# A change to a kernel

A Trainium2 kernel in Tile. Each change is traced through the code before it is run; then its result is given, and at the end why.

## The inputs

From the reference program:

~~~python
D_MODEL = 1024
BATCH = 1
SEQ = 512
DEPTH = 1
HGRN_KDIM = 128
HGRN_VDIM = 128
HGRN_HEADS = D_MODEL // HGRN_KDIM
HGRN_WIDTH = HGRN_HEADS * HGRN_KDIM
GLA_CHUNK = 64
SG_CHUNK = 128
SG_GROUP_CH = 128
SG_GROUPS = D_MODEL // SG_GROUP_CH
SG_WIDTH = SG_GROUPS * SG_GROUP_CH
IN_SPLITS = (HGRN_WIDTH, HGRN_WIDTH, HGRN_WIDTH, HGRN_WIDTH, HGRN_WIDTH,
             SG_WIDTH, SG_WIDTH, SG_WIDTH, D_MODEL, D_MODEL)
IN_WIDTH = 5 * HGRN_WIDTH + 3 * SG_WIDTH + 2 * D_MODEL
RMS_EPS = 1e-6
LN_EPS = 1e-5
LB_FLOOR = 1e-20
CHUNK = 64
MIX_WIDTH = D_MODEL
POOL_WIDTH = MIX_WIDTH // 2
POOL_WINDOWS = (2, 4, 8, 16)
POOL_GROUP = POOL_WIDTH // len(POOL_WINDOWS)
ATTN_HEADS = 8
HEAD_DIM = (MIX_WIDTH - POOL_WIDTH) // ATTN_HEADS
ATTN_WIDTH = ATTN_HEADS * HEAD_DIM
IDX_HEADS = 8
IDX_DIM = 64
TOPK_MAX = 256
Q_BLOCK = 128
ROPE_THETA = 10000.0
MEM_TOKENS = 256
MEM_HEADS = 4
MEM_HEAD_DIM = 128
MEM_WIDTH = MEM_HEADS * MEM_HEAD_DIM
N_GROUPS = 4
EXPERTS_PER_GROUP = 8
def setup_inputs(seed=0):
    out = dict(first_inputs(seed))
    for name, value in second_inputs(seed + 1).items():
        if name != "x":
            out[name + "_2"] = value
    return out
def setup_inputs(seed=0):
    import zlib
    import numpy as np
    out = dict(_drawn_inputs(seed))
    spreads = {}
    factors = {'ln_b': 3.783,
     'q_norm_2': 5.612,
     'k_norm_2': 4.76,
     'idx_k_norm_2': 3.475,
     'xattn_norm_2': 5.247,
     'mem_norm_2': 4.311,
     'xattn_q_norm_2': 5.267,
     'xattn_k_norm_2': 7.776,
     'router_group_b_2': 19.16,
     'router_expert_b_2': 35.247,
     'ffn_norm_2': 8.0}
    for name, (base, spread) in spreads.items():
        noise = np.random.default_rng([zlib.crc32(name.encode()), seed]).standard_normal(out[name].shape)
        drawn = base * np.exp(spread * noise) if base else spread * noise
        out[name] = __import__('jax').numpy.asarray(drawn.astype(out[name].dtype))
    for name, factor in factors.items():
        out[name] = (out[name] * factor).astype(out[name].dtype)
    return out
~~~

## The kernel

This version passes the check below. Parts that the changes do not touch are left out, as marked.

~~~python
import concourse.bass as bass
import concourse.tile as tile
from concourse import mybir
F32 = mybir.dt.float32
F32R = mybir.dt.float32r
BF = mybir.dt.bfloat16
I32 = mybir.dt.int32
U8 = mybir.dt.uint8
AF = mybir.ActivationFunctionType
OP = mybir.AluOpType
AX = mybir.AxisListType
PSUM = bass.MemoryType.PSUM
DRAM = bass.MemoryType.DRAM
S = 512
D = 1024
NEG = -3.0e38
GONE = -3.3e38
NOTOK = 1024.0
def host_consts():
    import numpy as np
    c = {}
    p = np.arange(128)
# ... lines 23 to 35 left out
    cnt = np.zeros((4, 16), np.float32)
    for g, w in enumerate((2, 4, 8, 16)):
        cnt[g] = 1.0 / np.minimum(np.arange(1, 17), w)
# ... lines 39 to 42 left out
def ap_of(t, off, dims):
    return bass.AP(tensor=t.tensor, offset=t.offset + off, ap=[t.ap[0]] + [list(d) for d in dims])
def body(tc, I, out, dbg=None, upto=99):
    with tc.tile_pool(name="sb", bufs=1) as sb, tc.tile_pool(name="ps", bufs=2, space=PSUM) as ps, \
            tc.tile_pool(name="dr", bufs=1, space=DRAM) as dr:
        program(tc, I, out, sb, ps, dr, dbg, upto)
def program(tc, I, out, sb, ps, dr, dbg, upto):
    nc = tc.nc
    def dump(name, ap):
        if dbg is not None and name in dbg:
            nc.sync.dma_start(dbg[name], ap)
    def c1(shape, name, dt=F32):
        return sb.tile(shape, dt, name=name)
    def a16(name, dt=F32, shape=(128, 8, 512)):
        return sb.tile(list(shape), dt, name=name, tag="a16", bufs=6)
    def w2(name, shape=(128, 512), dt=F32, bufs=4):
        return sb.tile(list(shape), dt, name=name, tag="s2", bufs=bufs)
    def s4(name, shape=(128, 2, 512), dt=F32):
        return sb.tile(list(shape), dt, name=name, tag="s4", bufs=8)
    def row_bc(ap1, n, name, tag="s4", bufs=8, q=None):
        t = sb.tile([128, n], F32, name=name, tag=tag, bufs=bufs)
        (q or nc.scalar).dma_start(t, bass.AP(tensor=ap1.tensor, offset=ap1.offset, ap=[[0, 128], [1, n]]))
        return t
    def col(ap1, k, name, tag=None, q=None):
        t = sb.tile([128, k], F32, name=name, tag=tag or name, bufs=6 if tag else 1)
        (q or nc.scalar).dma_start(t, bass.AP(tensor=ap1.tensor, offset=ap1.offset, ap=[[1, 128], [128, k]]))
        return t
# ... lines 70 to 74 left out
    def load_x(i):
        xt = s4(f"x{i}", (128, D))
        nc.sync.dma_start(xt, I["x"][0, i * 128:(i + 1) * 128, :])
        xts.append(xt)
# ... lines 79 to 85 left out
    pend = []
    def flush(keep=0):
        while len(pend) > keep:
            pend.pop(0)()
    def rstd_of(ss, n, k, eps, name):
        r = sb.tile([128, k], F32, name=name, tag="rstd", bufs=6)
        nc.gpsimd.tensor_scalar(r, ss, 1.0 / n, eps, OP.mult, OP.add)
        nc.gpsimd.tensor_tensor(r, r, mhalf[:, :k], OP.pow)
        return r
    def split(src, hi, lo, gain=None, eng=None):
        if gain is None:
            nc.scalar.activation(hi, src, AF.Copy)
            (eng or nc.vector).tensor_tensor(lo, src, hi.bitcast(F32), OP.subtract)
        else:
            nc.scalar.activation(hi, src, AF.Copy, scale=gain)
            nc.vector.scalar_tensor_tensor(lo, src, gain, hi.bitcast(F32), OP.mult, OP.subtract)
    def load_w(src, c0, n, name, kb=8, dst=None, eng=None):
        ncol = src.shape[1]
        if dst is None:
            w = sb.tile([128, 2, kb, n], F32R, name=name, tag="w16", bufs=2)
            dst = (w[:, 0], w[:, 1])
        hi, lo = dst
        k2 = kb // 2
        for b in range(2):
            raw = sb.tile([128, k2, n], F32, name=f"{name}_r{b}", tag="wr", bufs=2)
            nc.sync.dma_start(raw, bass.AP(tensor=src.tensor, offset=src.offset + c0 + b * k2 * 128 * ncol,
                                           ap=[[ncol, 128], [128 * ncol, k2], [1, n]]))
            split(raw, hi[:, b * k2:(b + 1) * k2], lo[:, b * k2:(b + 1) * k2], eng=eng)
        return hi, lo
    def mm3(o, ah, al, bh, bl, first=True, last=True):
        nc.tensor.matmul(o, ah, bh, start=first, stop=False)
        nc.tensor.matmul(o, ah, bl, start=False, stop=False)
        nc.tensor.matmul(o, al, bh, start=False, stop=last)
    def pmm(name):
        return ps.tile([128, 512], F32, name=name, tag="mm", bufs=3)
    def psm(name):
        return ps.tile([128, 512], F32, name=name, tag="sm", bufs=3)
    def ptp(name):
        return ps.tile([128, 512], F32, name=name, tag="tp", bufs=2)
    def proj_T(o, w, c0, act, kb=8, m=128):
        for k in range(kb):
            mm3(o, w[0][:, k, c0:c0 + m], w[1][:, k, c0:c0 + m], act[0][:, k, :], act[1][:, k, :],
                k == 0, k == kb - 1)
    def proj_tok(o, act, i, w, c0, n, ks, kw=None, first=True, last=True):
        kw = ks if kw is None else kw
        for j, (k, k2) in enumerate(zip(ks, kw)):
            mm3(o, act[0][:, k, i * 128:(i + 1) * 128], act[1][:, k, i * 128:(i + 1) * 128],
                w[0][:, k2, c0:c0 + n], w[1][:, k2, c0:c0 + n],
                first and j == 0, last and j == len(ks) - 1)
    def to_T(src, i, dst, nk=8):
        for k0 in range(0, nk, 4):
            p = ptp(f"tp_{dst[0].tensor.name}_{i}_{k0}")
            for k in range(4):
                nc.tensor.transpose(p[:, k * 128:(k + 1) * 128], src[:, (k0 + k) * 128:(k0 + k + 1) * 128], ident)
            pv = p.rearrange("p (k t) -> p k t", k=4)
            split(pv, dst[0][:, k0:k0 + 4, i * 128:(i + 1) * 128], dst[1][:, k0:k0 + 4, i * 128:(i + 1) * 128])
    def sumsq(src, name):
        scr = w2(name + "_s", (128, D), BF)
        ss = sb.tile([128, 1], F32, name=name + "_q", tag="ss", bufs=4)
        nc.scalar.activation(scr, src, AF.Square, accum_out=ss)
        return ss
    def norm_tile(dst, src, wb, name, eps=1e-6):
        r = rstd_of(sumsq(src, name), D, 1, eps, name + "_r")
        nc.vector.scalar_tensor_tensor(dst, src, r, wb, OP.mult, OP.mult)
    def e8(name, shape, dt=F32):
        return sb.tile(list(shape), dt, name=name, tag="e8", bufs=3)
# ... lines 152 to 176 left out
    cmask = sb.tile([128, 6, 64], U8, name="cmask", tag="cm", bufs=1)
# ... lines 178 to 181 left out
    V = a16("V", F32, (128, 4, 1024))
    y = V
    st = {}
    def gla_proj(h):
        hp, j = divmod(h, 2)
        c0 = h * 128
        if j == 0:
# ... lines 189 to 198 left out
            for jj in range(2):
                G = a16(f"G{h + jj}", F32, (128, 8, 512))
                T = e8(f"T{h + jj}", (128, 2048))
# ... lines 202 to 222 left out
    def gla_gate(hp):
        wg = load_w(w_in, 4 * D + hp * 256, 256, f"wga{hp}")
        gate = s4(f"gate{hp}", (128, 4, 256))
        for ip in range(2):
            p = pmm(f"pg{hp}_{ip}")
            for ii in range(2):
                proj_tok(p[:, ii * 256:(ii + 1) * 256], hT, 2 * ip + ii, wg, 0, 256, range(8))
            gv = gate[:, 2 * ip:2 * ip + 2, :]
            pv = p.rearrange("p (i c) -> p i c", i=2)
            nc.scalar.activation(gv, pv, AF.Sigmoid)
            nc.vector.tensor_tensor(gv, gv, pv, OP.mult)
        st["gate", hp] = gate
    def gla_scores(h):
# ... lines 236 to 249 left out
        def blocks(kt, qt, name, other=0):
            p = psm(name)
            for c in range(4):
                for j in range(2):
                    k0, q0 = c * 128 + j * 64, c * 128 + (j ^ other) * 64
                    nc.tensor.matmul(p[64 * j:64 * j + 64, c * 64:c * 64 + 64], kt[:, k0:k0 + 64], qt[:, q0:q0 + 64],
                                     start=True, stop=True)
            return p[:, 0:256].rearrange("p (c t) -> p c t", c=4)
        def put(src, other, copy):
            for j in range(2):
                js = slice(64 * j, 64 * j + 64)
                copy(ap_of(G[js], 2048 + (j ^ other) * 64, [[128, 4], [1, 64]]), src[js])
# ... lines 262 to 264 left out
        B = w2(f"B{h}", (128, 4, 64))
        nc.scalar.activation(B, pl, AF.Copy)
        def widen(m):
            nb = 256 // m
            a, sa = toff[m]
            nc.vector.tensor_tensor(
                ap_of(G, 0, [[512, 2], [2 * m, nb], [1, m]]), ap_of(G, 0, [[512, 2], [2 * m, nb], [1, m]]),
                ap_of(T, a + 1, [[sa, 2], [2, nb], [0, m]]), OP.mult)
            nc.vector.tensor_tensor(
                ap_of(G, 1024 + m, [[512, 2], [2 * m, nb], [1, m]]),
                ap_of(G, 1024 + m, [[512, 2], [2 * m, nb], [1, m]]),
                ap_of(T, a + sa, [[-sa, 2], [2, nb], [0, m]]), OP.mult)
# ... lines 277 to 313 left out
    def gla_out(h):
# ... lines 315 to 328 left out
        ss = sb.tile([128, 4], F32, name=f"oss{h}", tag="ss4", bufs=2)
# ... lines 330 to 336 left out
    def sg_input():
# ... lines 338 to 349 left out
        for i in range(4):
            bst = sb.tile([128, 2, 6], F32, name=f"bst{i}", tag="bst", bufs=2)
# ... lines 352 to 390 left out
    wsT = sb.tile([128, 8, 128], F32, name="wsT", tag="s4", bufs=8)
# ... lines 392 to 420 left out
    yd = dr.tile([2 * S, D], F32, name="yd")
    zero = s4("zero", (128, D))
    nc.gpsimd.memset(zero, 0.0)
    nc.scalar.dma_start(yd.rearrange("(i p) d -> p i d", p=128), ap_of(zero, 0, [[0, 8], [1, D]]))
    SC = float(128 ** -0.5)
    mmT = a16("mmT", F32R, (128, 2, 8, 256))
    mw = row_bc(I["mem_norm_2"], D, "mw")
    for i in range(2):
        xt = s4(f"mem{i}", (128, D))
        nc.sync.dma_start(xt, I["mem_2"][0, i * 128:(i + 1) * 128, :])
        norm_tile(xt, xt, mw, f"nm_{i}")
        pend.append(lambda i=i, xt=xt: to_T(xt, i, (mmT[:, 0], mmT[:, 1])))
    gq = col(I["xattn_q_norm_2"], 1, "gqx", "rstd")
    gk = col(I["xattn_k_norm_2"], 1, "gkx", "rstd")
    nc.vector.tensor_tensor(gq, gq, gk, OP.mult)
    nc.vector.tensor_scalar(gq, gq, SC, None, OP.mult)
    ctok = sb.tile([128, 4], F32, name="ctok", tag="rstd", bufs=6)
    nc.scalar.dma_start(ctok, I["c_tok"])
    rbf = sb.tile([128, 3, 128], BF, name="rbf", tag="cm", bufs=1)
    trib, oneb = rbf[:, 0], rbf[:, 1]
    mh = rbf[:, 2].rearrange("p (i e) -> p i e", i=4)
    nc.vector.tensor_scalar(trib, iota, ctok[:, 0:1], None, OP.is_gt)
    nc.gpsimd.memset(oneb, 1.0)
    tk = c1([128, 8], "tk")
    nc.vector.tensor_scalar(tk[:, 0:4], ctok, -NOTOK, None, OP.add)
# ... lines 446 to 449 left out
    def head_norm(p, name, nh, hd):
        t = s4(name)
        nc.scalar.activation(t[:, 0, :], p, AF.Square)
        ss = sb.tile([128, nh], F32, name=name + "_q", tag="ss8", bufs=4)
        nc.vector.tensor_reduce(ss, t[:, 0, :].rearrange("p (h v) -> p h v", h=nh), AX.X, OP.add)
        r = rstd_of(ss, hd, nh, 1e-6, name + "_r")
        nc.vector.tensor_tensor(t[:, 1, :].rearrange("p (h v) -> p h v", h=nh),
                                p.rearrange("p (h v) -> p h v", h=nh), ap_of(r, 0, [[1, nh], [0, hd]]), OP.mult)
        return t
    def kv_unit(c):
        w = load_w(I["xattn_wkv_2"][0], c * 256, 256, f"wkv{c}")
        p = pmm(f"pkv{c}")
        for i in range(2):
            proj_tok(p[:, i * 256:(i + 1) * 256], (mmT[:, 0], mmT[:, 1]), i, w, 0, 256, range(8))
        if c >= 2:
            nc.scalar.activation(vm[:, :, (c - 2) * 256:(c - 1) * 256], p.rearrange("p (i c) -> p i c", i=2),
                                 AF.Copy)
            return
        kn = head_norm(p, f"km{c}", 4, 128)[:, 1, :]
        def turn():
            tp = ptp(f"tkm{c}")
            for h in range(2):
                for i in range(2):
                    nc.tensor.transpose(tp[:, h * 256 + i * 128:h * 256 + i * 128 + 128],
                                        kn[:, i * 256 + h * 128:i * 256 + h * 128 + 128], ident)
            nc.scalar.activation(kmT[:, 2 * c:2 * c + 2, :], tp.rearrange("p (h m) -> p h m", h=2), AF.Copy,
                                 scale=gq[:, 0:1])
        pend.append(turn)
    for c in range(4):
        wm = load_w(w_in, 9 * D + c * 256, 256, f"wmb{c}")
        wb = load_w(I["w_proj_b"][0], c * 256, 256, f"wpb{c}")
        for j in range(2):
            pm_ = pmm(f"pmb{c}_{j}")
            proj_T(pm_, wm, j * 128, hT)
            s = w2(f"smb{c}_{j}")
            nc.scalar.activation(s, pm_, AF.Sigmoid)
            pb = pmm(f"ppb{c}_{j}")
            proj_T(pb, wb, j * 128, yb)
            nc.vector.tensor_tensor(s, pb, s, OP.mult)
            m_ = mg[:, 2 * c + j, :]
            nc.vector.tensor_tensor(m_, m_, s, OP.add)
        flush()
        if c > 0:
            kv_unit(c - 1)
    flush()
    mT = (a16("mT_h", F32R), a16("mT_l", F32R))
    for k in range(8):
        split(mg[:, k, :], mT[0][:, k, :], mT[1][:, k, :])
    kv_unit(3)
    def load_w4(src, name, eng=None):
        ws = [load_w(src, c * 256, 256, f"{name}{c}", eng=eng) for c in range(2)]
        hi, lo = a16(name + "_H", F32R), a16(name + "_L", F32R)
        for c in range(2):
            ws.append(load_w(src, 512 + c * 256, 256, f"{name}{2 + c}",
                             dst=(hi[:, :, c * 256:(c + 1) * 256], lo[:, :, c * 256:(c + 1) * 256]), eng=eng))
        return ws
    def residual(i, c, n, p, xt):
        nc.vector.tensor_tensor(xt[:, c * n:(c + 1) * n], p, xt[:, c * n:(c + 1) * n], OP.add)
    x1d = dr.tile([S, D], F32, name="x1d")
    x2d = dr.tile([S, D], F32, name="x2d")
    h2T = (a16("h2T_h", F32R), a16("h2T_l", F32R))
    fw = row_bc(I["final_norm_w"], D, "fw")
    nw = row_bc(I["mix_norm_2"], D, "mxw")
    wo = load_w4(I["w_out"][0], "wo")
    for ip in range(2):
        xt = [s4(f"xr{2 * ip + ii}", (128, D)) for ii in range(2)]
        for ii in range(2):
            i = 2 * ip + ii
            nc.sync.dma_start(xt[ii], I["x"][0, i * 128:(i + 1) * 128, :])
        for c in range(4):
            p = pmm(f"pwo{c}_{ip}")
            for ii in range(2):
                proj_tok(p[:, ii * 256:(ii + 1) * 256], mT, 2 * ip + ii, wo[c], 0, 256, range(8))
            for ii in range(2):
                residual(2 * ip + ii, c, 256, p[:, ii * 256:(ii + 1) * 256], xt[ii])
        flush()
        for ii in range(2):
            i = 2 * ip + ii
            norm_tile(xt[ii], xt[ii], fw, f"nf_{i}")
            nc.sync.dma_start(x1d[i * 128:(i + 1) * 128, :], xt[ii])
            norm_tile(xt[ii], xt[ii], nw, f"n2_{i}")
            pend.append(lambda i=i, x=xt[ii]: to_T(x, i, h2T))
    if dbg is not None and "x1" in dbg:
        nc.sync.dma_start(dbg["x1"], x1d.rearrange("(i p) d -> p i d", p=128))
    if upto <= 1:
        return
    w_in2 = I["w_in_2"][0]
    ropes = e8("ropes", (128, 4, 2, 4, 64))
    rope, ri, rq, rk = (ropes[:, a] for a in range(4))
    nc.scalar.dma_start(rope, I["c_rope"])
    def rope_gain(ap1, name, t):
        g = row_bc(ap1, 64, name + "_g", tag="s2", bufs=4)
        nc.vector.tensor_tensor(t[:, 0], rope[:, 0], ap_of(g, 0, [[0, 4], [1, 64]]), OP.mult)
        nc.vector.tensor_tensor(t[:, 1, :, 0:32], rope[:, 1, :, 0:32], ap_of(g, 32, [[0, 4], [1, 32]]), OP.mult)
        nc.vector.tensor_tensor(t[:, 1, :, 32:64], rope[:, 1, :, 32:64], ap_of(g, 0, [[0, 4], [1, 32]]), OP.mult)
    rope_gain(I["idx_k_norm_2"], "ri", ri)
    rope_gain(I["k_norm_2"], "rk", rk)
    rope_gain(I["q_norm_2"], "rq", rq)
    def rotate(t, tab, i0, ni, nh, name, outs):
# ... lines 549 to 553 left out
        for a in range(2):
            nc.gpsimd.tensor_tensor(ap_of(t2, a * 32, [[nh * 64, ni], [64, nh], [1, 32]]),
                                    ap_of(x, 32 - a * 32, [[nh * 64, ni], [64, nh], [1, 32]]),
                                    ap_of(tab, 256 + i0 * 64 + a * 32, [[64, ni], [0, nh], [1, 32]]), OP.mult)
        t1v = t1.rearrange("p (i h v) -> p i h v", i=ni, h=nh)
        for o in (outs or [t1v]):
            nc.gpsimd.tensor_tensor(o, t1v, t2.rearrange("p (i h v) -> p i h v", i=ni, h=nh), OP.add)
        return t1
    qk = a16("qk", F32, (128, 2, 4, 512))
# ... lines 563 to 567 left out
    sc1 = sb.tile([128, 256], F32, name="sc1", tag="sc1", bufs=1)
    scs = [None, sc1, ksc[:, 1024:1408], ksc[:, 1408:1920]]
    def load_qk(off, c, name):
        return load_w(w_in2, off + c * 256, 256, f"w{name}{c}")
    def qk_unit(w, c, ip, name, tab, norm, put):
        p = pmm(f"p{name}{c}_{ip}")
        for ii in range(2):
            proj_tok(p[:, ii * 256:(ii + 1) * 256], h2T, 2 * ip + ii, w, 0, 256, range(8))
        if norm:
            x = head_norm(p, f"{name}n{c}_{ip}", 8, 64)
        else:
            x = s4(f"{name}x{c}_{ip}")
            nc.scalar.activation(x[:, 1, :], p, AF.Copy)
        ro = rotate(x, tab, 2 * ip, 2, 4, f"{name}o{c}_{ip}", None)
        def turn():
            tp = ptp(f"t{name}{c}_{ip}")
            for pp in range(2):
                for ii in range(2):
                    nc.tensor.transpose(tp[:, pp * 256 + ii * 128:pp * 256 + ii * 128 + 128],
                                        ro[:, ii * 256 + pp * 128:ii * 256 + pp * 128 + 128], ident)
            put(tp.rearrange("p (a t) -> p a t", a=2), c, ip)
        pend.append(turn)
    def put_qi(tp, c, ip):
        nc.scalar.activation(qiT[:, 2 * c:2 * c + 2, ip * 256:(ip + 1) * 256], tp, AF.Copy)
    def put_k(tp, c, ip):
        nc.scalar.activation(kT[:, 2 * c:2 * c + 2, ip * 256:(ip + 1) * 256], tp, AF.Copy)
    def put_q(tp, c, ip):
        nc.scalar.activation(qT[:, 2 * c:2 * c + 2, ip * 256:(ip + 1) * 256], tp, AF.Copy)
    wqi = [load_qk(2048, c, "qi") for c in range(2)]
    for c in range(2):
        qk_unit(wqi[c], c, 0, "qi", rope, False, put_qi)
    turns = pend[2:]
    del pend[2:]
    flush()
    pend.extend(turns)
    for c in range(2):
        qk_unit(wqi[c], c, 1, "qi", rope, False, put_qi)
        flush(2)
    w = load_w(w_in2, 2560, 72, "wki")
    p = pmm("pki")
    proj_T(p[:72], w, 0, h2T, m=72)
    kw = w2("kwT")
    nc.scalar.activation(kw[:72], p[:72], AF.Copy)
    tp = ptp("tki")
    for i in range(4):
        nc.tensor.transpose(tp[:, i * 72:(i + 1) * 72], kw[:72, i * 128:(i + 1) * 128], ident[:72, :72])
    wi = c1([128, 4, 8], "wi")
    nc.scalar.activation(wi, ap_of(tp, 64, [[72, 4], [1, 8]]), AF.Copy, scale=float(64 ** -0.5 * 8 ** -0.5))
    ki = w2("ki", (128, 4, 64))
    nc.scalar.activation(ki, ap_of(tp, 0, [[72, 4], [1, 64]]), AF.Copy)
    kt = s4("kin", (128, 2, 256))
    kif = ki.rearrange("p a b -> p (a b)")
    nc.scalar.activation(kt[:, 0, :], kif, AF.Square)
    kss = sb.tile([128, 4], F32, name="kss", tag="ss8", bufs=4)
    nc.vector.tensor_reduce(kss, kt[:, 0, :].rearrange("p (h v) -> p h v", h=4), AX.X, OP.add)
    kr = rstd_of(kss, 64, 4, 1e-6, "kr")
    nc.vector.tensor_tensor(kt[:, 1, :].rearrange("p (h v) -> p h v", h=4), ki, ap_of(kr, 0, [[1, 4], [0, 64]]), OP.mult)
    kz = w2("kz", (128, 4, 2, 64))
    rotate(kt, ri, 0, 4, 1, "rki", [kz[:, :, a, None, :] for a in range(2)])
    def turn_kz():
        tp = ptp("tkz")
        for i in range(4):
            nc.tensor.transpose(tp[:, i * 128:(i + 1) * 128], kz[:, i].rearrange("p a c -> p (a c)"), ident)
        nc.scalar.activation(kiT, tp, AF.Copy)
    pend.append(turn_kz)
    bias = [adm] + [None] * 3
    def score(i):
        n = 128 * (i + 1)
        acc = scs[i]
        for h in range(8):
            p = psm(f"ps{i}_{h}")
            hs = slice(64 * (h % 2), 64 * (h % 2) + 64)
            nc.tensor.matmul(p[:, :n], qiT[hs, h // 2, i * 128:(i + 1) * 128], kiT[hs, :n], start=True, stop=True)
            rl = w2(f"rl{i}_{h}")
            nc.scalar.activation(rl[:, :n], p[:, :n], AF.Relu)
            if h == 0:
                nc.vector.tensor_scalar(acc, rl[:, :n], wi[:, i, 0:1], 0.0, OP.mult, OP.add)
            else:
                nc.vector.scalar_tensor_tensor(acc, rl[:, :n], wi[:, i, h:h + 1], acc, OP.mult, OP.add)
        nc.vector.tensor_tensor(acc[:, n - 128:n], acc[:, n - 128:n], adm, OP.add)
        bias[i] = acc
    def topk(i):
        acc = bias[i]
        for rd in range(16):
            m8 = sb.tile([128, 8], F32, name=f"m8_{i}_{rd}", tag="m8", bufs=6)
            nc.vector.max(m8, acc)
            nc.vector.match_replace(acc, m8, acc, NEG)
        nc.vector.tensor_scalar(acc, acc, NEG, -1e30, OP.is_gt, OP.mult)
    wk = load_qk(1024, 0, "k")
    qk_unit(wk, 0, 0, "k", rk, True, put_k)
    flush(2)
    qk_unit(wk, 0, 1, "k", rk, True, put_k)
    flush(2)
    wk = load_qk(1024, 1, "k")
    for ip in range(2):
        qk_unit(wk, 1, ip, "k", rk, True, put_k)
        flush(1)
        score(1 + ip)
    pcat = a16("pcat", F32R, (128, 2, 4, 512))
    cnt = c1([128, 4, 16], "cnt")
    nc.sync.dma_start(cnt, bass.AP(tensor=I["c_cnt"].tensor, offset=0, ap=[[0, 128], [16, 4], [1, 16]]))
    psc = col(I["pool_scale_2"], 4, "psc", q=nc.sync)
    pw = w2("pw", (128, 4, 128))
    nc.scalar.dma_start(pw, I["pool_w_2"][0].rearrange("g c d -> c g d"))
    pool_in = []
    def pool_unit(c):
        w = load_w(w_in2, c * 256, 256, f"wpu{c}", eng=nc.gpsimd)
        for j in range(2):
            g = 2 * c + j
            p = pmm(f"ppu{g}")
            proj_T(p, w, j * 128, h2T)
            ub = s4(f"pool{g}")
            cs, mx, win = ub[:, 0, :], ub[:, 1, :], 2 << g
            u = w2(f"poolu{g}")
            nc.scalar.activation(u, p, AF.Copy)
            nc.vector.tensor_tensor_scan(cs, u, u, 0.0, OP.add, OP.bypass)
            nc.gpsimd.tensor_tensor(mx[:, win:], cs[:, win:], cs[:, :512 - win], OP.subtract)
            nc.vector.tensor_tensor(mx[:, :win], cs[:, :win], cnt[:, g, :win], OP.mult)
            nc.vector.tensor_tensor(mx[:, :win], mx[:, :win], u[:, :win], OP.subtract)
            nc.vector.scalar_tensor_tensor(mx[:, win:], mx[:, win:], 1.0 / win, u[:, win:], OP.mult, OP.subtract)
            pool_in.append(mx)
            yield
    def pool_out(g):
        pp_ = psm(f"ppm{g}")
        nc.tensor.matmul(pp_, pw[:, g, :], pool_in[g], start=True, stop=True)
        split(pp_, pcat[:, 0, g, :], pcat[:, 1, g, :], psc[:, g:g + 1])
    flush()
    score(3)
    for c in range(2):
        wq = load_qk(512, c, "q")
        for ip in range(2):
            qk_unit(wq, c, ip, "q", rq, True, put_q)
            flush(1)
    def v_unit(c, ip):
        p = pmm(f"pvv{c}_{ip}")
        for ii in range(2):
            proj_tok(p[:, ii * 256:(ii + 1) * 256], h2T, 2 * ip + ii, wv2[c], 0, 256, range(8))
        nc.scalar.activation(v[:, 2 * ip:2 * ip + 2, c * 256:(c + 1) * 256],
                             p.rearrange("p (i c) -> p i c", i=2), AF.Copy)
    topk(1)
    wv2 = [load_w(w_in2, 1536 + c * 256, 256, f"wvv{c}") for c in range(2)]
    for c in range(2):
        v_unit(c, 0)
        flush()
    acat = a16("acat", F32R, (128, 2, 4, 512))
    def attend(i):
        n = 128 * (i + 1)
        po = []
        for pr in range(4):
            pm_ = s4(f"pm{i}_{pr}")
            mx = sb.tile([128, 8], F32, name=f"mx{i}_{pr}", tag="mx8", bufs=6)
            for hh in range(2):
                h = 2 * pr + hh
                p = psm(f"pS{i}_{h}")
                hs = slice(64 * hh, 64 * hh + 64)
                nc.tensor.matmul(p[:, :n], qT[hs, pr, i * 128:(i + 1) * 128], kT[hs, pr, :n], start=True, stop=True)
                nc.vector.tensor_tensor_reduce(out=pm_[:, hh, :n], in0=p[:, :n], in1=bias[i][:, :n], scale=1.0,
                                               scalar=NEG, op0=OP.add, op1=OP.max, accum_out=mx[:, hh:hh + 1])
            nc.vector.tensor_scalar(mx[:, 2:4], mx[:, 0:2], -0.125, None, OP.mult)
            for hh in range(2):
                nc.scalar.activation(pm_[:, hh, :n], pm_[:, hh, :n], AF.Exp, bias=mx[:, 2 + hh:3 + hh], scale=0.125,
                                     accum_out=mx[:, 4 + hh:5 + hh])
            nc.vector.reciprocal(mx[:, 6:8], mx[:, 4:6])
            for hh in range(2):
                nc.scalar.activation(pm_[:, hh, :n], pm_[:, hh, :n], AF.Copy, scale=mx[:, 6 + hh:7 + hh])
            def gather(pr=pr, pm_=pm_):
                if pr == 0:
                    po.append(pmm(f"pat{i}"))
                pt = s4(f"PT{i}_{pr}")
                for hh in range(2):
# ... lines 738 to 740 left out
                    if hh:
                        nc.scalar.activation(pt[:, hh, :n], tp[:, :n], AF.Copy)
                    else:
                        nc.vector.tensor_copy(pt[:, hh, :n], tp[:, :n])
                for j in range(i + 1):
# ... lines 746 to 750 left out
                if pr == 3:
                    split(po[0].rearrange("p (a t) -> p a t", a=4), acat[:, 0, :, i * 128:(i + 1) * 128],
                          acat[:, 1, :, i * 128:(i + 1) * 128])
            pend.append(gather)
            yield
    def fill_first():
        for c in range(2):
            v_unit(c, 1)
            yield
        for c in range(2):
            yield from pool_unit(c)
            if c == 0:
                topk(3)
        for g in range(4):
            pool_out(g)
        yield
    fill = fill_first()
    for i in range(2):
        for _ in attend(i):
            next(fill, None)
            flush(2)
        if i == 0:
            topk(2)
    for _ in fill:
        pass
    wrt = w2("wrt", (128, 8, 40))
    nc.gpsimd.memset(wrt[:, :, 4:8], 0.0)
    nc.scalar.dma_start(wrt[:, :, 0:4], I["router_group_w_2"][0].rearrange("(p k) c -> p k c", p=128))
    nc.scalar.dma_start(wrt[:, :, 8:40], I["router_expert_w_2"][0].rearrange("(p k) c -> p k c", p=128))
# ... lines 780 to 782 left out
    nc.scalar.dma_start(fcol0, bass.AP(tensor=ffn.tensor, offset=ffn.offset, ap=[[1, 128], [128, 8]]))
    nc.gpsimd.tensor_tensor(wrt, wrt, ap_of(fcol, 0, [[1, 8], [0, 40]]), OP.mult)
    brb = c1([128, 40], "brb")
    nc.gpsimd.memset(brb, NEG)
    for ap1, c0, n in ((I["router_group_b_2"], 0, 4), (I["router_expert_b_2"], 8, 32)):
        nc.scalar.dma_start(brb[:, c0:c0 + n], bass.AP(tensor=ap1.tensor, offset=ap1.offset, ap=[[0, 128], [1, n]]))
    nwx = row_bc(I["xattn_norm_2"], D, "xaw")
    wo2 = load_w4(I["w_out_2"][0], "wo2", nc.gpsimd)
    def mix_out(ip):
        xt = [s4(f"xs{2 * ip + ii}", (128, D)) for ii in range(2)]
        for ii in range(2):
            i = 2 * ip + ii
            nc.sync.dma_start(xt[ii], x1d[i * 128:(i + 1) * 128, :])
        for c in range(4):
            p = pmm(f"pwo2{c}_{ip}")
            for ii in range(2):
                proj_tok(p[:, ii * 256:(ii + 1) * 256], (pcat[:, 0], pcat[:, 1]), 2 * ip + ii, wo2[c], 0, 256,
                         range(4), last=False)
                proj_tok(p[:, ii * 256:(ii + 1) * 256], (acat[:, 0], acat[:, 1]), 2 * ip + ii, wo2[c], 0, 256,
                         range(4), range(4, 8), first=False)
            for ii in range(2):
                residual(2 * ip + ii, c, 256, p[:, ii * 256:(ii + 1) * 256], xt[ii])
            yield
        for ii in range(2):
            i = 2 * ip + ii
            nc.sync.dma_start(x2d[i * 128:(i + 1) * 128, :], xt[ii])
            h = s4(f"h3_{i}", (128, D))
            norm_tile(h, xt[ii], nwx, f"n3_{i}")
            turns.append(lambda i=i, x=h: to_T(x, i, h3T))
    turns = []
    fill = mix_out(0)
    for i in range(2, 4):
        for k, _ in enumerate(attend(i)):
            flush(2)
            if k % 2 or i == 3:
                next(fill, None)
    flush()
    for _ in fill:
        pass
    h3T = (a16("h3T_h", F32R), a16("h3T_l", F32R))
    for _ in mix_out(1):
        pass
    for f in turns[:2]:
        f()
    pend.extend(turns[2:])
    if dbg is not None and "x2" in dbg:
        nc.sync.dma_start(dbg["x2"], x2d.rearrange("(i p) d -> p i d", p=128))
# ... lines 830 to 834 left out
    def load_gu(e, name, tag="a16", steps=False):
        gu = sb.tile([128, 2, 8, 256], F32, name=f"gu{name}", tag=tag, bufs=6 if tag == "a16" else 2)
        if name in ("0", "1"):
            fetch = [lambda c=c, w=w: nc.sync.dma_start(gu[:, c], w[e].rearrange("(k p) f -> p k f", p=128))
                     for c, w in enumerate((wge, wue))]
        else:
            fetch = [lambda c=c, w=w: nc.sync.dma_start(gu[:, c].rearrange("p k f -> p (k f)"),
                                                        w[e].rearrange("(p k) f -> p (k f)", p=128))
# ... lines 843 to 848 left out
    def load_dn(es, name, tag, steps=False):
        if tag == "wr":
            dn = [sb.tile([128, D], F32, name=f"dn{name}_{f}", tag="wr", bufs=2) for f in range(2)]
# ... lines 852 to 854 left out
        else:
            t = sb.tile([128, len(es), 2, D], F32, name=f"dn{name}", tag=tag, bufs=3 if tag == "e8" else 2)
# ... lines 857 to 865 left out
    PLACES = ((("a16", "a16"), ("e8", "e8")), (("a16", "a16"), ("w16",)), (("a16", "w16"), ("e8", "wr")))
# ... lines 867 to 869 left out
    def xq_unit(c, ip):
        p = pmm(f"pxq{c}_{ip}")
        for ii in range(2):
            proj_tok(p[:, ii * 256:(ii + 1) * 256], h3T, 2 * ip + ii, wxq[c], 0, 256, range(8))
        qn = head_norm(p, f"xqn{c}_{ip}", 4, 128)[:, 1, :]
        def turn():
            tp = ptp(f"txq{c}_{ip}")
            for h in range(2):
                for ii in range(2):
                    nc.tensor.transpose(tp[:, h * 256 + ii * 128:h * 256 + ii * 128 + 128],
                                        qn[:, ii * 256 + h * 128:ii * 256 + h * 128 + 128], ident)
            nc.scalar.activation(qm[:, 2 * c:2 * c + 2, ip * 256:(ip + 1) * 256],
                                 tp.rearrange("p (a t) -> p a t", a=2), AF.Copy)
        pend.append(turn)
    for c in range(2):
        xq_unit(c, 0)
    turns = pend[2:]
    del pend[2:]
    flush()
    pend.extend(turns)
    for c in range(2):
        xq_unit(c, 1)
        flush(2)
    wxo = [load_w(I["xattn_wo_2"][0], c * 512, 512, f"wxo{c}", kb=4) for c in range(2)]
    fx = a16("fx", F32, (128, 4, D))
# ... lines 895 to 897 left out
    def xatt(i):
        po = []
        for hp in range(2):
# ... lines 901 to 905 left out
            mx = sb.tile([128, 8], F32, name=f"xmx{i}_{hp}", tag="mx8", bufs=6)
            nc.vector.tensor_reduce(mx[:, 0:2], p.rearrange("p (h m) -> p h m", h=2), AX.X, OP.max)
            nc.vector.tensor_scalar(mx[:, 2:4], mx[:, 0:2], -1.0, None, OP.mult)
            pept = s4(f"xpe{i}_{hp}")
            pe, pt = pept[:, 0, :], pept[:, 1, :]
            for hh in range(2):
                nc.scalar.activation(pe[:, hh * 256:(hh + 1) * 256], p[:, hh * 256:(hh + 1) * 256], AF.Exp,
                                     bias=mx[:, 2 + hh:3 + hh], accum_out=mx[:, 4 + hh:5 + hh])
            nc.vector.reciprocal(mx[:, 6:8], mx[:, 4:6])
            for hh in range(2):
# ... lines 916 to 936 left out
    CAP = 64
    x3d = dr.tile([S, D], F32, name="x3d")
# ... lines 939 to 941 left out
    def carve(*shape):
        n = 1
        for x in shape:
            n *= x
        o, rbo[0] = rbo[0], rbo[0] + n
        assert rbo[0] <= 2048
        dims, step = [], n
        for x in shape:
            step //= x
            dims.append([step, x])
        return ap_of(rb, o, dims)
    lg = carve(4, 40)
    def cross_out(i):
        xt = fx[:, i, :]
        scr = w2(f"n4_{i}_s", (128, 512), BF)
        ss = sb.tile([128, 2], F32, name=f"n4_{i}_q", tag="ss", bufs=4)
# ... lines 958 to 984 left out
    V_ = nc.vector
    R2 = sb.tile([128, 2, 4, 2, 32], F32, name="R2", tag="sc1", bufs=1)
# ... lines 987 to 990 left out
    def route(i):
        def top(src, k, b, name):
            m8 = sb.tile([128, 8], F32, name=f"{name}8_{i}", tag="m8", bufs=6)
            V_.max(m8, src)
            V_.tensor_copy(best[:, i, b, 0:k], m8[:, 0:k])
            rest = carve(src.shape[-1])
            V_.match_replace(rest, best[:, i, b, :], src, GONE)
            return rest
# ... lines 999 to 1032 left out
    def count(i):
        for i2 in range(i + 1):
            nc.tensor.matmul(cnts[:, i * 32:(i + 1) * 32], trib if i2 == i else oneb, mh[:, i2, :],
                             start=i2 == 0, stop=i2 == i)
        vv = carve(2)
        V_.scalar_tensor_tensor(vv, cnts[:, i * 32:i * 32 + 2], 1.0, mh[:, i, 0:2], OP.add, OP.mult)
        V_.tensor_tensor(sel[:, i], ap_of(iota, 1, [[0, 2], [1, 64]]), ap_of(vv, 0, [[1, 2], [0, 64]]), OP.is_equal)
    def place(i):
        Cn = carve(2, 32)
        V_.tensor_tensor(Cn, ohs[:, :, i, :], ap_of(cnts, i * 32, [[0, 2], [1, 32]]), OP.mult)
        V_.tensor_reduce(pos[:, i, :], Cn, AX.X, OP.add)
        V_.tensor_tensor(am[:, i], ap_of(iota, 0, [[0, 2], [1, 64]]), ap_of(pos, i * 2, [[1, 2], [0, 64]]), OP.is_equal)
    def lists_of(p, i, src):
        for j in range(2):
            for par in range(2):
                nc.tensor.matmul(p[64 * par:64 * par + 64, 0:16], am[:, i, j, :],
                                 ap_of(src[:, j, i, :], par, [[2, 16]]),
                                 start=j == 0 and i == 0, stop=j == 1 and i == 3)
    for i in range(4):
        for _ in xatt(i):
# ... lines 1053 to 1071 left out
    def rows_of(i):
        for k in range(8):
            nc.tensor.matmul(rows0[k // 4][:, (k % 4) * 128:(k % 4 + 1) * 128], fx[:, i, k * 128:(k + 1) * 128],
                             sel[:, i].rearrange("p e s -> p (e s)"), start=i == 0 and k % 4 == 0,
                             stop=i == 3 and k % 4 == 3)
# ... lines 1077 to 1087 left out
    def tokens(p, n, name):
        src = sb.tile([128, n], I32, name=name + "_i", tag=name[:2] + "_i")
        V_.tensor_scalar(src, p, NOTOK, None, OP.add)
        e = sb.tile([128, n], F32, name=name + "_e", tag=name[:2] + "_e")
        V_.tensor_scalar(e, p, NOTOK, None, OP.add)
        return src, e
    def places(p, n):
        row, rowf = c1([128, n], "row", I32), c1([128, n], "rowf")
        V_.tensor_scalar(row, p, NOTOK, None, OP.add)
        V_.tensor_scalar(rowf, p, NOTOK, None, OP.add)
        src, e = c1([128, n], "srci", I32), c1([128, n], "srcf")
        V_.tensor_scalar(e, rowf, float(S), -float(S), OP.is_ge, OP.mult)
        V_.tensor_tensor(e, e, rowf, OP.add)
        V_.tensor_copy(src, e)
        return row, src, e
# ... lines 1103 to 1105 left out
    def fetch_rows(h, sidx):
        nc.gpsimd.indirect_dma_start(out=h, out_offset=None, in_=x3d,
                                     in_offset=bass.IndirectOffsetOnAxis(ap=sidx, axis=0),
                                     bounds_check=S - 1, oob_is_err=False)
    def turn_rows(h, name):
        for k0 in range(0, 8, 4):
            tp = ptp(f"thg{name}_{k0}")
            for k in range(4):
                nc.tensor.transpose(tp[:, k * 128:(k + 1) * 128], ap_of(h, k0 + k, [[8, 128]]), ident)
            yield tp
    def expert_up(rows, r, gate, ws, name, between=None):
# ... lines 1117 to 1132 left out
        return sh
    def expert_down(sh, ws, src, name, last=False, row=None):
        m = 128 // len(ws)
        sa, hd = sh[:, 0:256], sh[:, 256:512].rearrange("p (f t) -> p f t", f=2)
# ... lines 1137 to 1158 left out
        def down(half):
            hs = slice(half * 512, half * 512 + 512)
            po = psm(f"pdn{name}_{half}")
            for f in range(2):
                for a, (gu, dn) in enumerate(ws):
                    nc.tensor.matmul(po[m * a:m * a + m, :], hd[:, f, m * a:m * a + m], dn[f][:, hs],
                                     start=f == 0, stop=f == 1)
            split(po, yh[:, hs], yl[:, hs])
        def where():
            put.append(w2(f"put{name}", dt=F32R))
            for i in range(4):
                V_.tensor_scalar(put[0][:, i * 128:(i + 1) * 128], iota, float(128 * i), src, OP.add, OP.is_equal)
        def add(i, half):
            p = (pmm if half else psm)(f"pad{name}_{i}_{half}")
            hs = slice(half * 512, half * 512 + 512)
            pi = put[0][:, i * 128:(i + 1) * 128]
            nc.tensor.matmul(p, pi, yh[:, hs], start=True, stop=False)
            nc.tensor.matmul(p, pi, yl[:, hs], start=False, stop=True)
            V_.tensor_tensor(fx[:, i, hs], fx[:, i, hs], p, OP.add)
        def add_rows():
            where()
            for i in range(4):
                for half in range(2):
                    add(i, half)
# ... lines 1183 to 1197 left out
    def results():
        ys = [sb.tile([128, 4, D], F32, name=f"yt{j}", tag=tag, bufs=n)
              for j, (tag, n) in enumerate((("w16", 2), ("a16", 6)))]
        for i in range(4):
            for j in range(2):
                t = ys[j][:, i, :]
                nc.sync.dma_start(t, yd[j * S + i * 128:j * S + (i + 1) * 128, :])
            nc.gpsimd.tensor_tensor(ys[0][:, i, :], ys[0][:, i, :], ys[1][:, i, :], OP.add)
        for i in range(4):
            V_.tensor_tensor(fx[:, i, :], fx[:, i, :], ys[0][:, i, :], OP.add)
# ... lines 1208 to 1212 left out
    def other_lists():
        for c in range(2):
            p = psm(f"pgl{c}")
            for i in range(4):
                lists_of(p, i, R2[:, :, :, c, :])
            V_.tensor_copy(grs[:, c, :], p[:, 0:16])
        pall = psm("pall")
        for i in range(4):
            nc.tensor.matmul(pall[:, 0:32], oneb, mh[:, i, :], start=i == 0, stop=i == 3)
        V_.tensor_reduce(nmx, pall[:, 0:32], AX.X, OP.max)
        V_.tensor_copy(nmi, nmx)
    add_rows = None
    ONEHOT = (2, 5, 8, 11, 14, 15)
    for r in range(16):
        es, (gtags, dtags), last = (2 * r, 2 * r + 1), PLACES[r % 3], r == 15
# ... lines 1228 to 1255 left out
    with tc.If(nval > CAP):
        with tc.For_i(0, 32, 1) as e:
# ... lines 1258 to 1263 left out
            for j in range(2):
                rx = sb.tile([128, 4, 3], F32, name=f"rx{j}v", tag=f"rx{j}")
# ... lines 1266 to 1270 left out
            for rr in range(4):
# ... lines 1272 to 1279 left out
                gx_ = sb.tile([128, 2], F32, name=f"lx{rr}_g", tag="lx_g")
# ... lines 1281 to 1286 left out
def kernel(**inputs):
# ... lines 1288 to 1294 left out
    arrays, I = {}, {}
    for name, a in host.items():
        a = np.ascontiguousarray(a)
        arrays["in_" + name] = a
        I[name] = nc.dram_tensor("in_" + name, a.shape, mybir.dt.from_np(a.dtype), kind="ExternalInput").ap()
    out = nc.dram_tensor("out", (1, S, D), F32, kind="ExternalOutput").ap()
# ... lines 1301 to 1305 left out
~~~

## The check

Each version is built for the chip and then run in the instruction-level simulator with its race detector on. The run must end, and the outputs must be finite and agree with the reference within bounds. A version can fail by a data race, a semaphore race, a deadlock, NaN or inf, wrong values, a read of memory that it has not written, or a refusal by the build. The simulator fills memory that was never written with NaN and refuses most reads of bytes that still belong to an earlier tile. Tile gives a tile its slot at its first write; tiles of one tag take their slots in the order in which the code first writes them, while other ready work may be reordered; a deadlock over slots is found when the kernel is built.

## Change 1, to the kernel above

~~~diff
--- before.py
+++ after.py
@@ -516,19 +516,30 @@
         for ii in range(2):
             i = 2 * ip + ii
             nc.sync.dma_start(xt[ii], I["x"][0, i * 128:(i + 1) * 128, :])
-        for c in range(4):
-            p = pmm(f"pwo{c}_{ip}")
-            for ii in range(2):
-                proj_tok(p[:, ii * 256:(ii + 1) * 256], mT, 2 * ip + ii, wo[c], 0, 256, range(8))
-            for ii in range(2):
-                residual(2 * ip + ii, c, 256, p[:, ii * 256:(ii + 1) * 256], xt[ii])
-        flush()
-        for ii in range(2):
+        def normed(ii):
             i = 2 * ip + ii
             norm_tile(xt[ii], xt[ii], fw, f"nf_{i}")
             nc.sync.dma_start(x1d[i * 128:(i + 1) * 128, :], xt[ii])
             norm_tile(xt[ii], xt[ii], nw, f"n2_{i}")
             pend.append(lambda i=i, x=xt[ii]: to_T(x, i, h2T))
+        if ip == 0:
+            for c in range(4):
+                p = pmm(f"pwo{c}_{ip}")
+                for ii in range(2):
+                    proj_tok(p[:, ii * 256:(ii + 1) * 256], mT, 2 * ip + ii, wo[c], 0, 256, range(8))
+                for ii in range(2):
+                    residual(2 * ip + ii, c, 256, p[:, ii * 256:(ii + 1) * 256], xt[ii])
+            for ii in range(2):
+                normed(ii)
+        else:
+            for ii in range(2):
+                for c2 in range(2):
+                    p = pmm(f"pwo{c2}_{ip}_{ii}")
+                    for c in range(2):
+                        proj_tok(p[:, c * 256:(c + 1) * 256], mT, 2 * ip + ii, wo[2 * c2 + c], 0, 256, range(8))
+                    residual(2 * ip + ii, c2, 512, p, xt[ii])
+                normed(ii)
+                flush(1)
     if dbg is not None and "x1" in dbg:
         nc.sync.dma_start(dbg["x1"], x1d.rearrange("(i p) d -> p i d", p=128))
     if upto <= 1:
@@ -596,13 +607,10 @@
     wqi = [load_qk(2048, c, "qi") for c in range(2)]
     for c in range(2):
         qk_unit(wqi[c], c, 0, "qi", rope, False, put_qi)
-    turns = pend[2:]
-    del pend[2:]
+    turns = pend[-2:]
+    del pend[-2:]
     flush()
     pend.extend(turns)
-    for c in range(2):
-        qk_unit(wqi[c], c, 1, "qi", rope, False, put_qi)
-        flush(2)
     w = load_w(w_in2, 2560, 72, "wki")
     p = pmm("pki")
     proj_T(p[:72], w, 0, h2T, m=72)
@@ -629,6 +637,9 @@
         for i in range(4):
             nc.tensor.transpose(tp[:, i * 128:(i + 1) * 128], kz[:, i].rearrange("p a c -> p (a c)"), ident)
         nc.scalar.activation(kiT, tp, AF.Copy)
+    for c in range(2):
+        qk_unit(wqi[c], c, 1, "qi", rope, False, put_qi)
+        flush(2)
     pend.append(turn_kz)
     bias = [adm] + [None] * 3
     def score(i):
@@ -655,14 +666,16 @@
         nc.vector.tensor_scalar(acc, acc, NEG, -1e30, OP.is_gt, OP.mult)
     wk = load_qk(1024, 0, "k")
     qk_unit(wk, 0, 0, "k", rk, True, put_k)
-    flush(2)
+    flush(1)
+    score(1)
     qk_unit(wk, 0, 1, "k", rk, True, put_k)
-    flush(2)
+    flush(1)
+    score(2)
     wk = load_qk(1024, 1, "k")
     for ip in range(2):
         qk_unit(wk, 1, ip, "k", rk, True, put_k)
         flush(1)
-        score(1 + ip)
+    score(3)
     pcat = a16("pcat", F32R, (128, 2, 4, 512))
     cnt = c1([128, 4, 16], "cnt")
     nc.sync.dma_start(cnt, bass.AP(tensor=I["c_cnt"].tensor, offset=0, ap=[[0, 128], [16, 4], [1, 16]]))
@@ -682,8 +695,8 @@
             nc.scalar.activation(u, p, AF.Copy)
             nc.vector.tensor_tensor_scan(cs, u, u, 0.0, OP.add, OP.bypass)
             nc.gpsimd.tensor_tensor(mx[:, win:], cs[:, win:], cs[:, :512 - win], OP.subtract)
-            nc.vector.tensor_tensor(mx[:, :win], cs[:, :win], cnt[:, g, :win], OP.mult)
-            nc.vector.tensor_tensor(mx[:, :win], mx[:, :win], u[:, :win], OP.subtract)
+            nc.gpsimd.tensor_tensor(mx[:, :win], cs[:, :win], cnt[:, g, :win], OP.mult)
+            nc.gpsimd.tensor_tensor(mx[:, :win], mx[:, :win], u[:, :win], OP.subtract)
             nc.vector.scalar_tensor_tensor(mx[:, win:], mx[:, win:], 1.0 / win, u[:, win:], OP.mult, OP.subtract)
             pool_in.append(mx)
             yield
@@ -692,7 +705,6 @@
         nc.tensor.matmul(pp_, pw[:, g, :], pool_in[g], start=True, stop=True)
         split(pp_, pcat[:, 0, g, :], pcat[:, 1, g, :], psc[:, g:g + 1])
     flush()
-    score(3)
     for c in range(2):
         wq = load_qk(512, c, "q")
         for ip in range(2):
@@ -723,7 +735,7 @@
                 nc.tensor.matmul(p[:, :n], qT[hs, pr, i * 128:(i + 1) * 128], kT[hs, pr, :n], start=True, stop=True)
                 nc.vector.tensor_tensor_reduce(out=pm_[:, hh, :n], in0=p[:, :n], in1=bias[i][:, :n], scale=1.0,
                                                scalar=NEG, op0=OP.add, op1=OP.max, accum_out=mx[:, hh:hh + 1])
-            nc.vector.tensor_scalar(mx[:, 2:4], mx[:, 0:2], -0.125, None, OP.mult)
+            nc.scalar.activation(mx[:, 2:4], mx[:, 0:2], AF.Copy, scale=-0.125)
             for hh in range(2):
                 nc.scalar.activation(pm_[:, hh, :n], pm_[:, hh, :n], AF.Exp, bias=mx[:, 2 + hh:3 + hh], scale=0.125,
                                      accum_out=mx[:, 4 + hh:5 + hh])
@@ -793,22 +805,34 @@
         for ii in range(2):
             i = 2 * ip + ii
             nc.sync.dma_start(xt[ii], x1d[i * 128:(i + 1) * 128, :])
-        for c in range(4):
-            p = pmm(f"pwo2{c}_{ip}")
-            for ii in range(2):
-                proj_tok(p[:, ii * 256:(ii + 1) * 256], (pcat[:, 0], pcat[:, 1]), 2 * ip + ii, wo2[c], 0, 256,
-                         range(4), last=False)
-                proj_tok(p[:, ii * 256:(ii + 1) * 256], (acat[:, 0], acat[:, 1]), 2 * ip + ii, wo2[c], 0, 256,
-                         range(4), range(4, 8), first=False)
-            for ii in range(2):
-                residual(2 * ip + ii, c, 256, p[:, ii * 256:(ii + 1) * 256], xt[ii])
-            yield
-        for ii in range(2):
+        def part(p, i, c):
+            proj_tok(p, (pcat[:, 0], pcat[:, 1]), i, wo2[c], 0, 256, range(4), last=False)
+            proj_tok(p, (acat[:, 0], acat[:, 1]), i, wo2[c], 0, 256, range(4), range(4, 8), first=False)
+        def normed(ii):
             i = 2 * ip + ii
             nc.sync.dma_start(x2d[i * 128:(i + 1) * 128, :], xt[ii])
             h = s4(f"h3_{i}", (128, D))
             norm_tile(h, xt[ii], nwx, f"n3_{i}")
             turns.append(lambda i=i, x=h: to_T(x, i, h3T))
+        if ip == 0:
+            for c in range(4):
+                p = pmm(f"pwo2{c}_{ip}")
+                for ii in range(2):
+                    part(p[:, ii * 256:(ii + 1) * 256], 2 * ip + ii, c)
+                for ii in range(2):
+                    residual(2 * ip + ii, c, 256, p[:, ii * 256:(ii + 1) * 256], xt[ii])
+                yield
+            for ii in range(2):
+                normed(ii)
+        else:
+            for ii in range(2):
+                for c2 in range(2):
+                    p = pmm(f"pwo2{c2}_{ip}_{ii}")
+                    for c in range(2):
+                        part(p[:, c * 256:(c + 1) * 256], 2 * ip + ii, 2 * c2 + c)
+                    residual(2 * ip + ii, c2, 512, p, xt[ii])
+                    yield
+                normed(ii)
     turns = []
     fill = mix_out(0)
     for i in range(2, 4):
~~~

### Trace

1. The diff, in order.
- `w_out` loop: for `ip == 1` each token tile gets its own `pmm` bank per pair of `c`; `normed` is new; `flush()` becomes `flush(1)` in the second trip. Touches `pend`, tags mm, tp, s4, and `wo`.
- After the `ip = 0` `qi` units: `pend[2:]` becomes `pend[-2:]`.
- The two `qk_unit(wqi[c], c, 1, ...)` calls move below `wki`, `pki`, `kz` and `turn_kz`. Touches w16, mm, s2, s4.
- `k` section: `flush(1)` for `flush(2)`; `score(1)`, `score(2)`, `score(3)` move earlier.
- `pool_unit`: two `mx[:, :win]` operations move from Vector to GpSimd.
- `attend`: `mx[:, 2:4]` by a ScalarE Copy with scale -0.125.
- `mix_out`: `part`, `normed`, and a per-tile path for `ip == 1`.

2. `w_out`, entry. Is `pend` empty? A plain `flush()` precedes `mT`, and `kv_unit(3)` returns at `if c >= 2` without appending, so it is. Trip `ip = 0` leaves [T0, T1]. Trip `ip = 1`, `ii = 0`: T2 is appended and `flush(1)` runs T0 and T1. `ii = 1`: T3 is appended and T2 runs. Left over: [T3]. `normed` reads `ip` and `xt` in its own trip, and its lambda binds `i` and `x` by default arguments, so late binding does no harm.

3. `w_out`, arithmetic. For `c2 = 1`, columns 0:256 and 256:512 of `p` take `wo[2]` and `wo[3]`, that is output columns 512:768 and 768:1024. `residual(i, 1, 512, p, xt)` adds to `xt[:, 512:1024]`, which matches. Could the second group's `start` spoil the first? The PSUM page of the Trainium skill says a `first_mm` clears bits, not data, over the bank; the first group has already ended, so its sums stay. The output is 512 fp32, one bank.

4. `pend[-2:]`. After the two `qi` units `pend` is [T3, qi00, qi10]. The slice holds the two turns back and `flush()` runs T3. With the old `pend[2:]` qi00 would have been flushed as well; the new index fits the new count. `h2T` is then complete in program order before `proj_T(p[:72], w, 0, h2T, m=72)`. The `ip = 0` units read tokens 0 to 255 only, filled by T0 and T1.

5. The moved `qi` units. Which w16 slots are held when `wki` is loaded? `load_w` with `dst` None does `sb.tile([128, 2, kb, n], F32R, name=name, tag="w16", bufs=2)`. `wqi = [load_qk(2048, c, "qi") for c in range(2)]` goes through `load_w` without `dst`, so it takes both slots: `wqi0` and `wqi1`. The next line that writes a w16 tile is `w = load_w(w_in2, 2560, 72, "wki")`, the third tile of the tag. It is smaller (n = 72), but a slot is sized for the largest tile of its tag, so it still needs a whole one.

6. When is a w16 slot free? A slot is given back after every access of its tile. `wqi0` is read by `qk_unit(wqi[0], 0, 0, ...)` and now also by `qk_unit(wqi[0], 0, 1, ...)`, which stands below `wki`. `wqi1` is the same with c = 1. Before the change, both `ip = 1` units stood above `wki`, so both slots came free without it.

7. Can the scheduler get out by running the `ip = 1` units first? Their inputs would be ready: `h2T` is filled, `wqi0` and `wqi1` are loaded. But their first write is into `p = pmm(f"p{name}{c}_{ip}")`, tag "mm", and `p = pmm("pki")` is written earlier in the code under the same tag. First writes within a tag keep code order, so `pqi0_1` cannot take an mm slot before `pki` has taken one. With 3 mm buffers the count is not the obstacle; the order is. `pki` is first written by `proj_T(p[:72], w, 0, h2T, m=72)`, whose weights are `wki`.

8. The ring, then: `wki`'s first write (by `split` into `hi`) waits for a w16 slot; that slot waits for the matmuls of `pqi0_1` or `pqi1_1`; `pqi0_1` waits in tag order for `pki`, and `pqi1_1` stands behind it; `pki` waits for `wki`. No member can move. Does a line break it? `load_qk` passes no `dst`, `load_w` gives `w` one tag, w16, with `bufs=2`, and no other pool serves `wki`. The ring stands on printed lines only.

9. s2 and s4 in the same area: two `ro` tiles plus `kz` are held during the moved units, as many as were held during `k` unit 0 before (qi01, qi11, kz). The tags inside `rotate` are partly left out, so no total is claimed.

10. `score` moves. After the first `k` unit `pend` is [qi01, qi11, kz, k00]; `flush(1)` runs the first three, so `kiT` and all of `qiT` are written before `score(1)`. `score(2)` and `score(3)` come later still, before `topk` reads `bias`.

11. Engine moves. The GpSimd operands `mx`, `cs`, `cnt`, `u` are all SBUF tiles, so its lack of PSUM access is not touched. `mx[:, 2:4]` by Copy computes the same product from SBUF into SBUF; Tile orders it behind the Vector reductions and ahead of the Exp.

12. `mix_out`. `ip = 0` still yields four times. For `ip = 1` `part` covers `wo2[2 * c2 + c]` at matching columns, and `turns` gets its two entries per call in the same order, so `turns[:2]` still holds tiles 0 and 1. `h3T` is assigned before any of them runs.

13. Weighing. The hunks other than the moved `qi` units trace through. The slot cycle of step 8 does not depend on timing, since it rests on the two-slot w16 tag and the first-write order of mm, and the build is where it would be met, ahead of any run. The forecast is a deadlock over slots: `wki` for w16, against `pki` ahead of `pqi0_1` in mm.

Verdict before the run: it deadlocks (chance of passing: 3 in 100).

### Result

The version deadlocked.

~~~text
DeadlockException: Deadlock detected!
Tile wk0_r0_6692 (needed by I-6693, InstDMACopy from kernel.py::111) is waiting for a slot of tag 'wr' of pool 'sb' (bufs=2); all of that tag's slots are held by wki_r0_6508, wki_r1_6512.
Tile wki_6507 (needed by I-6510, InstActivation from kernel.py::97) is waiting for a slot of tag 'w16' of pool 'sb' (bufs=2); all of that tag's slots are held by wqi0_6363, wqi1_6372.
If the tiles on a line above must be live at the same time, raise bufs= for their tag or give some of them another tag.
  line 1325, in kernel: with tile.TileContext(nc, schedule_with_timeline_sim=True) as tc:
~~~

## Trying a fix

Steps 5 to 8 found this ring. `wki_6507` waits for w16, whose 2 slots `wqi0_6363` and `wqi1_6372` hold. The wr line follows: `wki_r0_6508` and `wki_r1_6512` await `split`, blocking `wk0_r0_6692`. Only unit c = 0 needs to return above `wki`; c = 1 can stay.

~~~diff
--- before.py
+++ after.py
@@ -612,4 +612,6 @@
     flush()
     pend.extend(turns)
+    qk_unit(wqi[0], 0, 1, "qi", rope, False, put_qi)
+    flush(2)
     w = load_w(w_in2, 2560, 72, "wki")
     p = pmm("pki")
@@ -638,7 +640,6 @@
             nc.tensor.transpose(tp[:, i * 128:(i + 1) * 128], kz[:, i].rearrange("p a c -> p (a c)"), ident)
         nc.scalar.activation(kiT, tp, AF.Copy)
-    for c in range(2):
-        qk_unit(wqi[c], c, 1, "qi", rope, False, put_qi)
-        flush(2)
+    qk_unit(wqi[1], 1, 1, "qi", rope, False, put_qi)
+    flush(2)
     pend.append(turn_kz)
     bias = [adm] + [None] * 3
~~~

`pqi0_1` now precedes `pki`, so `wqi0` gives its slot to `wki`; `wqi1` holds the other until `pqi1_1`. At the later unit, the turns for qi10, qi01 and qi11 plus `kz` hold four tiles, likely the whole s2 tag, the count the first `k` unit already needed. `flush(2)` then leaves qi01 and qi11 as before. The remaining risk is left-out `rotate` lines or a later fault hidden by this deadlock; both look small. Chance of passing: 85 in 100.

The patched version passed the check.

The build and the simulator run confirm that returning `qk_unit(wqi[0], 0, 1, ...)` above `wki` cures the deadlock; the patched version was not run on a chip. The patch gives up half of the moved pair: only unit c = 1 stays below `kz`. By the slot count, returning c = 1 instead would also free a slot; that was not tried. The s2 total was a guess at left-out `rotate` lines, marked "likely".

## Why change 1 failed

The rule is that a tile's slot is reused only after the tile's last access, while first writes within one tag keep code order; the first part is how Tile releases tiles, the second is in the check's description. Before the change, both `ip = 1` units stood above the load of `wki`, the next w16 tile after `wqi`, so no reader of `wqi` was left behind it.

On a chip. The build stops while the instructions are being ordered, so no program exists and nothing reaches a chip.

The trace in hindsight. The forecast was right. Step 5 decided it, with 6 to 8 closing the ring. Step 5 calls `wki` the third tile of the tag, which holds only counted from `wqi0`, since earlier loads such as the first two of `wo` use w16 too; the count of held slots is unaffected. The message confirms the w16 wait and its two holders; it does not name the mm link, which remains an inference that agrees with the patched version's pass. The trace did not follow the 'wr' wait, which is a consequence. Step 9 rested partly on lines left out of `rotate`, and said so. The patched version keeps `pend[-2:]`, the per-tile `w_out` and `mix_out` paths, the earlier `score` calls and the engine moves, so steps 2, 3, 4, 10, 11 and 12 agree with a run in the simulator, though no run tested any of these hunks alone.

To carry over. When a block that reads a tile is moved below the load of another tile of the same tag, count the slots held at that load, and check whether the moved block's own first writes stand, in some tag, behind a tile that needs that load.
